# A change to a kernel

A Trainium2 kernel in Tile. Each change is traced through the code before it is run; then its result is given, and at the end why.

## The inputs

From the reference program:

~~~python
D_MODEL = 1024
BATCH = 1
SEQ = 1024
DEPTH = 1
CHUNK = 64
Q_BLOCK = 128
MIX = D_MODEL
W_LRU = MIX // 2
LRU_BLOCKS = 8
LRU_BW = W_LRU // LRU_BLOCKS
LRU_C = 8.0
CONV_A = 4
SB_HEADS = 4
SB_DH = MIX // 4 // SB_HEADS
SB_W = SB_HEADS * SB_DH
DF_HEADS = 4
DF_DV = MIX // 4 // DF_HEADS
DF_DQK = DF_DV // 2
DF_W = DF_HEADS * DF_DV
D_FF = ((8 * D_MODEL // 3 + 255) // 256) * 256
CONV_FF = 3
EPS = 1e-6
IN_SIZES = [W_LRU, W_LRU, SB_W, SB_W, SB_W, DF_W, DF_W, DF_W]
P_IN = sum(IN_SIZES)
kernel_name = 'hybrid_rglru_stickbreak_diffattn_convffn'
_drawn_inputs = setup_inputs
def setup_inputs(seed: int = 0) -> dict:
    key = jax.random.key(seed)
    ks = jax.random.split(key, 24)
    f32 = jnp.float32
    def nrm(k, shape, fan_in):
        return jax.random.normal(k, shape, f32) * (fan_in ** -0.5)
    def gain(k, shape):
        return 1.0 + 0.02 * jax.random.normal(k, shape, f32)
    def small(k, shape):
        return 0.01 * jax.random.normal(k, shape, f32)
    a_c = jax.random.uniform(ks[8], (DEPTH, W_LRU), f32, minval=0.9, maxval=0.999)
    a_base = a_c ** (1.0 / LRU_C)
    return {
        'x': jax.random.normal(ks[0], (BATCH, SEQ, D_MODEL), f32),
        'norm1_g': gain(ks[1], (DEPTH, D_MODEL)),
        'w_in': nrm(ks[2], (DEPTH, D_MODEL, P_IN), D_MODEL),
        'conv_a_w': nrm(ks[3], (DEPTH, CONV_A, W_LRU), CONV_A),
        'conv_a_b': small(ks[4], (DEPTH, W_LRU)),
        'w_rgate': nrm(ks[5], (DEPTH, LRU_BLOCKS, LRU_BW, LRU_BW), LRU_BW),
        'b_rgate': small(ks[6], (DEPTH, W_LRU)),
        'w_igate': nrm(ks[7], (DEPTH, LRU_BLOCKS, LRU_BW, LRU_BW), LRU_BW),
        'b_igate': small(ks[9], (DEPTH, W_LRU)),
        'lru_lambda': jnp.log(a_base) - jnp.log1p(-a_base),
        'lam_q1': 0.1 * jax.random.normal(ks[10], (DEPTH, DF_DQK), f32),
        'lam_k1': 0.1 * jax.random.normal(ks[11], (DEPTH, DF_DQK), f32),
        'lam_q2': 0.1 * jax.random.normal(ks[12], (DEPTH, DF_DQK), f32),
        'lam_k2': 0.1 * jax.random.normal(ks[13], (DEPTH, DF_DQK), f32),
        'subln_g': gain(ks[14], (DEPTH, DF_DV)),
        'w_out': nrm(ks[15], (DEPTH, MIX, D_MODEL), MIX),
        'norm2_g': gain(ks[16], (DEPTH, D_MODEL)),
        'w_ff_up': nrm(ks[17], (DEPTH, D_MODEL, 2 * D_FF), D_MODEL),
        'conv_ff_w': nrm(ks[18], (DEPTH, CONV_FF, 2 * D_FF), CONV_FF),
        'conv_ff_b': small(ks[19], (DEPTH, 2 * D_FF)),
        'w_ff_down': nrm(ks[20], (DEPTH, D_FF, D_MODEL), D_FF),
        'final_g': gain(ks[21], (D_MODEL,)),
    }
def setup_inputs(seed=0):
    import zlib
    import numpy as np
    out = dict(_drawn_inputs(seed))
    spreads = {}
    factors = {'norm1_g': 2.986,
     'b_rgate': 31.432,
     'b_igate': 30.299,
     'lam_q2': 200.0,
     'subln_g': 26.122,
     'norm2_g': 4.36,
     'conv_ff_b': 23.028,
     'final_g': 20.753,
     'conv_a_b': 3.01}
    for name, (base, spread) in spreads.items():
        noise = np.random.default_rng([zlib.crc32(name.encode()), seed]).standard_normal(out[name].shape)
        drawn = base * np.exp(spread * noise) if base else spread * noise
        out[name] = __import__('jax').numpy.asarray(drawn.astype(out[name].dtype))
    for name, factor in factors.items():
        out[name] = (out[name] * factor).astype(out[name].dtype)
    return out
~~~

## The kernel

This version passes the check below.

~~~python
from contextlib import ExitStack, contextmanager
import concourse.bass as bass
import concourse.tile as tile
from concourse import bass_utils, mybir
from concourse.masks import make_identity
from concourse._compat import with_exitstack
F32 = mybir.dt.float32
F32R = mybir.dt.float32r
I32 = mybir.dt.int32
AF = mybir.ActivationFunctionType
ALU = mybir.AluOpType
PSUM = bass.MemoryType.PSUM
DRAM = bass.MemoryType.DRAM
P = 128
S = 1024
D = 1024
KT = D // P
HALF = 512
EPS = 1e-6
D_FF = 2816
NF = D_FF // P
LRU_C = 8.0
DF_SCALE = 32.0 ** -0.5
SB_SCALE = 64.0 ** -0.5
SLOPES = [2.0 ** (-2.0 * (h + 1)) for h in range(4)]
NEG = -1.0e30
LAM_INIT = 0.8 - 0.6 * 1.0
RSQRT_SEED = 0x5F3759DF
LATE = 0
CHORE = 0
FILL_0 = 8.0
FILL_D = 2.6
FILL_S = 2.6
@with_exitstack
def hybrid_trunk(ctx: ExitStack, tc: tile.TileContext, x, norm1_g, w_in, conv_a_w, conv_a_b,
                 w_rgate, b_rgate, w_igate, b_igate, lru_lambda, lam_q1, lam_k1, lam_q2, lam_k2,
                 subln_g, w_out, norm2_g, w_ff_up, conv_ff_w, conv_ff_b, w_ff_down, final_g, out):
    nc = tc.nc
    V, A, G, T = nc.vector, nc.scalar, nc.gpsimd, nc.tensor
    const = ctx.enter_context(tc.tile_pool(name="const", bufs=1))
    small = ctx.enter_context(tc.tile_pool(name="small", bufs=4))
    big = ctx.enter_context(tc.tile_pool(name="big", bufs=6))
    wst = ctx.enter_context(tc.tile_pool(name="wst", bufs=2))
    dram = ctx.enter_context(tc.tile_pool(name="dram", bufs=1, space=DRAM))
    ps2 = ctx.enter_context(tc.tile_pool(name="ps2", bufs=2, space=PSUM))
    bc = ExitStack()
    ps1 = bc.enter_context(tc.tile_pool(name="ps1", bufs=1, space=PSUM))
    def b16(name, shape=(P, 8, HALF)):
        return big.tile(list(shape), F32R, tag="b16", name=name)
    def two_banks(name):
        return ps2.tile([P, S], F32, tag="two", name=name)
    def bank_t(name):
        return ps1.tile([P, HALF], F32, tag="tp", name=name, bufs=2)
    jobs = []
    job_no = {}
    dma_done = [0]
    split_done = [0]
    parts = {}
    raws = {}
    def add_cols(name, w2d, c0):
        job_no[name] = len(jobs)
        jobs.append((name, w2d[:, c0:c0 + P].rearrange("(k p) c -> p k c", p=P), True, None))
    def add_row(name, w2d, k, dst=None):
        job_no[name] = len(jobs)
        jobs.append((name, w2d[k * P:(k + 1) * P, :], False, dst))
    def load_to(n):
        while dma_done[0] < min(n, len(jobs)):
            name, src, cols, _ = jobs[dma_done[0]]
            shape = [P, 8, P] if cols else [P, D]
            raw = wst.tile(shape, F32, tag="wraw", name=f"raw_{name}")
            nc.sync.dma_start(raw, src)
            raws[dma_done[0]] = raw
            dma_done[0] += 1
    def split_to(n):
        load_to(n)
        while split_done[0] < min(n, len(jobs)):
            i = split_done[0]
            name, src, cols, dst = jobs[i]
            shape = [P, 8, P] if cols else [P, D]
            if dst is None:
                hi = wst.tile(shape, F32R, tag="whi", name=f"hi_{name}")
                lo = wst.tile(shape, F32R, tag="wlo", name=f"lo_{name}")
            else:
                hi, lo = dst()
            raw = raws.pop(i)
            A.copy(hi, raw)
            V.tensor_tensor(lo, raw, hi, ALU.subtract)
            parts[name] = (hi, lo)
            split_done[0] += 1
    def weights(name):
        n = job_no[name]
        split_to(n + 1)
        load_to(n + 2)
        return parts.pop(name)
    def ahead(name, more=1):
        n = job_no[name]
        split_to(n + 1 + more)
        load_to(n + 3)
    FT = {}
    for p in range(2):
        FT[f"dk{p}"], FT[f"dq{p}"], FT[f"dv{p}"] = 2048 + P * p, 1792 + P * p, 2304 + P * p
        FT[f"sk{p}"], FT[f"sq{p}"], FT[f"sv{p}"] = 1280 + P * p, 1024 + P * p, 1536 + P * p
    for c in range(4):
        FT[f"xa{c}"], FT[f"ya{c}"] = P * c, 512 + P * c
    first = ["xa0", "ya0", "dk0", "dq0", "dv0"]
    later = ["dk1", "dq1", "dv1", "sk0", "sq0", "sv0", "xa1", "ya1", "sk1", "sq1", "sv1", "xa2",
             "ya2", "xa3", "ya3"]
    for nm in first + later:
        add_cols(nm, w_in[0], FT[nm])
    STREAM = [6, 0, 1, 7]
    KEEP = [4, 2, 3, 5]
    kept = {}
    keep_dst = {}
    for grp in range(4):
        for kt in STREAM:
            add_row(f"wo{grp}_{kt}", w_out[0], kt)
        if grp == 0:
            for kt in KEEP:
                add_row(f"wo{grp}_{kt}", w_out[0], kt, lambda kt=kt: keep_dst["f"](kt))
    NG = NF // 2
    dws = {}
    def down_dst(f):
        g, q = f // 2, f % 2
        if q == 0:
            dws[g] = b16(f"dw_{g}", (P, 2, 2, D))
        return dws[g][:, q, 0, :], dws[g][:, q, 1, :]
    for g in range(NG + 1):
        if g < NG:
            for f in (2 * g, 2 * g + 1):
                add_cols(f"u{f}", w_ff_up[0], f * P)
                add_cols(f"u{NF + f}", w_ff_up[0], (NF + f) * P)
        if g > 0:
            for f in (2 * g - 2, 2 * g - 1):
                add_row(f"wd{f}", w_ff_down[0], f, lambda f=f: down_dst(f))
    ident = const.tile([P, P], F32, name="ident")
    make_identity(nc, ident)
    zero = const.tile([P, P], F32, name="zero")
    bones = const.tile([P, P], F32, name="bones")
    pcol = const.tile([P, 32], F32, name="pcol")
    fcol = const.tile([P, 4 * 44], F32, name="fcol")
    gsub = const.tile([P, 1], F32, name="gsub")
    nlam = const.tile([P, 1], F32, name="nlam")
    spc = const.tile([P, 8], F32, name="spc")
    dfs = const.tile([P, 2], F32, name="dfs")
    caw = lambda k, c: pcol[:, 4 * k + c:4 * k + c + 1]
    cab = lambda c: pcol[:, 16 + c:17 + c]
    brg = lambda c: pcol[:, 20 + c:21 + c]
    big_b = lambda c: pcol[:, 24 + c:25 + c]
    ffw = lambda k, f: fcol[:, 44 * k + f:44 * k + f + 1]
    ffb = lambda f: fcol[:, 132 + f:133 + f]
    def rsqrt_col(ss, scale):
        v = small.tile([P, 1], F32, tag="rv", name="rv")
        y = small.tile([P, 1], F32, tag="ry", name="ry")
        q = small.tile([P, 1], F32, tag="rq", name="rq")
        V.tensor_scalar(v, ss, scale, EPS, ALU.mult, ALU.add)
        A.activation(y, v, AF.Sqrt)
        V.reciprocal(y, y)
        V.scalar_tensor_tensor(q, y, y, v, ALU.mult, ALU.mult)
        V.tensor_scalar(q, q, -0.5, 1.5, ALU.mult, ALU.add)
        V.tensor_tensor(y, y, q, ALU.mult)
        return y
    def rsqrt_bits(ss, n, scale):
        v = small.tile([P, n], F32, tag="bv", name="bv", bufs=2)
        y = small.tile([P, n], F32, tag="by", name="by", bufs=2)
        q = small.tile([P, n], F32, tag="bq", name="bq", bufs=2)
        V.tensor_scalar(v, ss, scale, EPS, ALU.mult, ALU.add)
        V.tensor_scalar(q.bitcast(I32), v.bitcast(I32), 1, None, ALU.logical_shift_right)
        V.tensor_scalar(y.bitcast(I32), q.bitcast(I32), -1, RSQRT_SEED, ALU.mult, ALU.add)
        for _ in range(3):
            V.tensor_tensor(q, y, y, ALU.mult)
            V.tensor_tensor(q, q, v, ALU.mult)
            V.tensor_scalar(q, q, -0.5, 1.5, ALU.mult, ALU.add)
            V.tensor_tensor(y, y, q, ALU.mult)
        return y
    def transpose_split(hn, hh, hl, t):
        q = (t % 4) * P
        for j in range(2):
            ps = bank_t(f"tp_{t}_{j}").rearrange("p (a b) -> p a b", a=4)
            for k in range(4):
                T.transpose(out=ps[:, k, :], in_=hn[:, (4 * j + k) * P:(4 * j + k + 1) * P], identity=ident)
            h = hh[:, 4 * j:4 * j + 4, q:q + P]
            A.copy(h, ps)
            V.tensor_tensor(hl[:, 4 * j:4 * j + 4, q:q + P], ps, h, ALU.subtract)
    def normed(xt, gb, hn, t):
        ss = small.tile([P, 1], F32, tag="ss", name="ss")
        A.activation(hn, xt, AF.Square, accum_out=ss)
        r = rsqrt_col(ss, 1.0 / D)
        V.scalar_tensor_tensor(hn, xt, r, gb, ALU.mult, ALU.mult)
    @contextmanager
    def later_by(n):
        tc.cur_priority += n
        yield
        tc.cur_priority -= n
    qk_dram = {}
    mix_dram = {}
    att_stack = ExitStack()
    att = att_stack.enter_context(tc.tile_pool(name="att", bufs=1))
    def at4(name):
        return att.tile([P, S + 8], F32, tag="at", name=name, bufs=5)
    def lr(name):
        return att.tile([P, S + 8], F32, tag="lr", name=name, bufs=5)
    def c2(name, dt=F32R):
        return att.tile([P, HALF], dt, tag="c2", name=name, bufs=8)
    gb1 = att.tile([P, S], F32, tag="o", name="gb1")
    xts = []
    for t in range(8):
        xt = (lr if t < 5 else at4)(f"x1_{t}")[:, 0:D]
        nc.sync.dma_start(xt, x[0, t * P:(t + 1) * P, :])
        if t == 0:
            nc.sync.dma_start(gb1, norm1_g.broadcast_to([P, D]))
        if t == 3:
            load_to(1)
        if t == 5:
            load_to(2)
        xts.append(xt)
    hTh = [b16("hTh0"), b16("hTh1")]
    hTl = [b16("hTl0"), b16("hTl1")]
    def mm3(ps, hi, lo, k, h, cs):
        T.matmul(ps, lhsT=hi[:, k, :], rhs=hTh[h][:, k, cs], start=(k == 0), stop=False)
        T.matmul(ps, lhsT=hi[:, k, :], rhs=hTl[h][:, k, cs], start=False, stop=False)
        T.matmul(ps, lhsT=lo[:, k, :], rhs=hTh[h][:, k, cs], start=False, stop=(k == KT - 1))
    def setup():
        G.memset(zero, 0.0)
        G.memset(bones, 0.0)
        G.memset(bones[0:64, 0:64], 1.0)
        G.memset(bones[64:128, 64:128], 1.0)
        for h in range(4):
            G.memset(dfs[64 * (h % 2):64 * (h % 2) + 64, h // 2:h // 2 + 1], DF_SCALE / SLOPES[h])
        prow = c2("prow", F32)[0:32, 0:P]
        r0 = 0
        for t, n in ((conv_a_w, 16), (conv_a_b, 4), (b_rgate, 4), (b_igate, 4), (lru_lambda, 4)):
            flat = t.rearrange("a b c -> (a b c)") if len(t.shape) == 3 else t.rearrange("a b -> (a b)")
            nc.sync.dma_start(prow[r0:r0 + n, :], flat.rearrange("(r p) -> r p", p=P))
            r0 += n
        pt = bank_t("pt")
        T.transpose(out=pt[:, 0:32], in_=prow, identity=ident[0:32, 0:32])
        V.tensor_copy(pcol, pt[:, 0:32])
        for hh in range(2):
            nc.sync.dma_start(gsub[64 * hh:64 * hh + 64, :], subln_g.rearrange("a d -> d a"))
        V.tensor_scalar(gsub, gsub, 1.0 - LAM_INIT, None, ALU.mult)
        wk = c2("wk", F32)
        lq = wk[:, 0:128].rearrange("p (a b) -> p a b", a=4)
        for j, t in enumerate((lam_q1, lam_k1, lam_q2, lam_k2)):
            nc.sync.dma_start(lq[:, j, :], t.broadcast_to([P, 32]))
        lprod = wk[:, 128:192].rearrange("p (a b) -> p a b", a=2)
        ls = wk[:, 192:194]
        V.tensor_tensor(lprod, lq[:, 0::2, :], lq[:, 1::2, :], ALU.mult)
        V.tensor_reduce(ls, lprod, mybir.AxisListType.X, ALU.add)
        A.activation(ls, ls, AF.Exp)
        V.tensor_tensor(nlam, ls[:, 1:2], ls[:, 0:1], ALU.subtract)
        V.tensor_scalar(nlam, nlam, -LAM_INIT, None, ALU.add)
        lam = pcol[:, 28:32]
        nl, ab, z, z2, po = (wk[:, 200 + 8 * j:204 + 8 * j] for j in range(5))
        V.tensor_scalar(nl, lam, -1.0, None, ALU.mult)
        V.tensor_tensor(ab, lam, nl, ALU.min)
        A.activation(ab, ab, AF.Exp)
        V.tensor_scalar(z, ab, 2.0, None, ALU.add)
        V.reciprocal(z, z)
        V.tensor_tensor(z, z, ab, ALU.mult)
        V.tensor_tensor(z2, z, z, ALU.mult)
        V.memset(po, 1.0 / 15.0)
        for n in (13, 11, 9, 7, 5, 3, 1):
            V.tensor_tensor(po, po, z2, ALU.mult)
            V.tensor_scalar(po, po, 1.0 / n, None, ALU.add)
        V.tensor_tensor(po, po, z, ALU.mult)
        V.tensor_scalar(po, po, 2.0, None, ALU.mult)
        V.tensor_scalar(nl, nl, 0.0, None, ALU.max)
        V.tensor_tensor(po, po, nl, ALU.add)
        V.tensor_scalar(spc[:, 0:4], po, -LRU_C, None, ALU.mult)
        V.tensor_scalar(spc[:, 4:8], po, LRU_C, None, ALU.mult)
    def setup_ff():
        cfw = conv_ff_w.rearrange("a b (r p) -> (a b r) p", p=P)
        cfb = conv_ff_b.rearrange("a (r p) -> (a r) p", p=P)
        for j in range(2):
            frow = c2(f"frow{j}", F32)[0:88, 0:P]
            if j == 0:
                nc.sync.dma_start(frow, cfw[0:88])
            else:
                nc.sync.dma_start(frow[0:44], cfw[88:132])
                nc.sync.dma_start(frow[44:88], cfb)
            pf = bank_t(f"pf{j}")
            T.transpose(out=pf[:, 0:88], in_=frow, identity=ident[0:88, 0:88])
            V.tensor_copy(fcol[:, 88 * j:88 * j + 88], pf[:, 0:88])
    tab = att.tile([P, S], F32, name="tab")
    def setup_tab():
        tabi = at4("tabi")[:, 0:S].bitcast(I32)
        G.iota(tabi, pattern=[[-1, S]], base=896, channel_multiplier=1)
        V.tensor_copy(tab, tabi)
        V.scalar_tensor_tensor(tab, tab, -1.0, tab, ALU.mult, ALU.min)
        G.memset(tab[0:64, S - 64:S], NEG)
    def spill(key, n, scale):
        feats = P // n
        dt = dram.tile([n, 2, feats, S], F32, name=f"d_{key}")
        qk_dram[key] = dt
        def consume(h, ps):
            cs = slice(h * HALF, (h + 1) * HALF)
            hi = c2(f"sh_{key}_{h}")
            lo = c2(f"sl_{key}_{h}")
            src = ps
            if scale is not None:
                src = c2(f"sf_{key}_{h}", F32)
                A.activation(src, ps, AF.Identity, scale=scale)
            A.copy(hi, src)
            V.tensor_tensor(lo, src, hi, ALU.subtract)
            nc.sync.dma_start(dt[:, 0, :, cs], hi.bitcast(F32))
            nc.sync.dma_start(dt[:, 1, :, cs], lo.bitcast(F32))
        return consume
    vts = {}
    def values(key):
        def consume(h, ps):
            if h == 0:
                vts[key] = att.tile([P, 8, 2, 2, 64], F32R, tag="vt", name=f"v_{key}", bufs=2)
            vt = vts[key]
            sf = c2(f"vf_{key}_{h}", F32)
            A.copy(sf, ps)
            tp = bank_t(f"vp_{key}_{h}")
            tpv = tp.rearrange("p (a b c) -> p a b c", a=4, b=2)
            for tb in range(4):
                T.transpose(out=tp[:, tb * P:(tb + 1) * P], in_=sf[:, tb * P:(tb + 1) * P], identity=ident)
            hi = vt[:, 4 * h:4 * h + 4, :, 0, :]
            A.copy(hi, tpv)
            V.tensor_tensor(vt[:, 4 * h:4 * h + 4, :, 1, :], tpv, hi, ALU.subtract)
        return consume
    lru = {}
    chores = []
    def chore(n=1):
        for _ in range(n):
            if not chores:
                return
            with later_by(CHORE):
                if next(chores[0], "end") == "end":
                    chores.pop(0)
    def branch_x(c):
        def consume(h, ps):
            if h == 0:
                chore(1000)
                lru[c] = {"xa": lr(f"xa_{c}")}
                G.memset(lru[c]["xa"][:, 0:3], 0.0)
            A.copy(lru[c]["xa"][:, 3 + h * HALF:3 + (h + 1) * HALF], ps)
            if h == 1:
                chores.append(recur_gates(c))
        return consume
    def branch_y(c):
        def consume(h, ps):
            if h == 0:
                lru[c]["ya"] = lr(f"ya_{c}")
            A.copy(lru[c]["ya"][:, h * HALF:(h + 1) * HALF], ps)
            if h == 1:
                chores.append(recur_scan(c))
        return consume
    def recur_gates(c):
        st = lru[c]
        xa = st["xa"]
        xc = lr(f"xc_{c}")[:, 0:S]
        A.activation(xc, xa[:, 3:3 + S], AF.Identity, bias=cab(c), scale=caw(3, c))
        yield
        for k in (2, 1, 0):
            V.scalar_tensor_tensor(xc, xa[:, k:k + S], caw(k, c), xc, ALU.mult, ALU.add)
            yield
        wg = []
        for nm, w in (("r", w_rgate), ("i", w_igate)):
            raw = c2(f"g{nm}_{c}", F32)
            G.memset(raw[:, 0:P], 0.0)
            for b in range(2):
                nc.sync.dma_start(raw[64 * b:64 * b + 64, 64 * b:64 * b + 64], w[0, 2 * c + b])
            gh = att.tile([P, P], F32R, tag="gw", name=f"gh{nm}_{c}", bufs=4)
            gl = att.tile([P, P], F32R, tag="gw", name=f"gl{nm}_{c}", bufs=4)
            V.tensor_copy(gh, raw[:, 0:P])
            V.tensor_tensor(gl, raw[:, 0:P], gh, ALU.subtract)
            wg.append((gh, gl))
        st["r"] = lr(f"r_{c}")[:, 0:S]
        st["i"] = lr(f"i_{c}")[:, 0:S]
        for h in range(2):
            cs = slice(h * HALF, (h + 1) * HALF)
            xh = c2(f"xh_{c}_{h}")
            xl = c2(f"xl_{c}_{h}")
            A.copy(xh, xc[:, cs])
            V.tensor_tensor(xl, xc[:, cs], xh, ALU.subtract)
            for nm, (gh, gl), b in (("r", wg[0], brg(c)), ("i", wg[1], big_b(c))):
                gp = bank_t(f"gp{nm}_{c}_{h}")
                T.matmul(gp, lhsT=gh, rhs=xh, start=True, stop=False)
                T.matmul(gp, lhsT=gh, rhs=xl, start=False, stop=False)
                T.matmul(gp, lhsT=gl, rhs=xh, start=False, stop=True)
                A.activation(st[nm][:, cs], gp, AF.Sigmoid, bias=b)
            yield
        V.tensor_tensor(st["i"], st["i"], xc, ALU.mult)
        yield
    def recur_scan(c):
        st = lru[c]
        r, i, ya = st["r"], st["i"], st["ya"][:, 0:S]
        a = lr(f"a_{c}")[:, 0:S]
        th = lr(f"th_{c}")[:, 0:S]
        A.activation(a, r, AF.Exp, scale=spc[:, c:c + 1])
        A.activation(th, r, AF.Tanh, scale=spc[:, 4 + c:5 + c])
        yield
        V.tensor_tensor(r, a, a, ALU.mult)
        V.scalar_tensor_tensor(th, r, 1.0, th, ALU.add, ALU.mult)
        yield
        A.activation(th, th, AF.Sqrt)
        A.activation(ya, ya, AF.Gelu_apprx_tanh)
        yield
        V.tensor_tensor(i, i, th, ALU.mult)
        yield
        V.tensor_tensor_scan(th, a, i, 0.0, ALU.mult, ALU.add)
        yield
        V.tensor_tensor(th, th, ya, ALU.mult)
        yield
        store_mixed(c, th, f"a{c}")
        lru.pop(c)
    def store_mixed(kt, o, name):
        md = dram.tile([2, P, S], F32, name=f"m_{kt}")
        mix_dram[kt] = md
        for h in range(2):
            cs = slice(h * HALF, (h + 1) * HALF)
            hi = c2(f"mh_{name}_{h}")
            lo = c2(f"ml_{name}_{h}")
            A.copy(hi, o[:, cs])
            V.tensor_tensor(lo, o[:, cs], hi, ALU.subtract)
            nc.gpsimd.dma_start(md[0, :, cs], hi.bitcast(F32))
            nc.gpsimd.dma_start(md[1, :, cs], lo.bitcast(F32))
    consumers = {}
    for p in range(2):
        consumers[f"dk{p}"] = spill(f"dk{p}", 4, None)
        consumers[f"dq{p}"] = spill(f"dq{p}", 4, dfs[:, p:p + 1])
        consumers[f"dv{p}"] = values(f"dv{p}")
        consumers[f"sk{p}"] = spill(f"sk{p}", 2, None)
        consumers[f"sq{p}"] = spill(f"sq{p}", 2, None)
        consumers[f"sv{p}"] = values(f"sv{p}")
    for c in range(4):
        consumers[f"xa{c}"] = branch_x(c)
        consumers[f"ya{c}"] = branch_y(c)
    def project(name, early=False):
        hi, lo = weights(name)
        for h in range(2):
            if early:
                ps = two_banks(f"pj_{name}_{h}")[:, 0:HALF]
            else:
                ps = ps1.tile([P, HALF], F32, tag="pj", name=f"pj_{name}_{h}")
            for k in range(KT):
                mm3(ps, hi, lo, k, h, slice(0, HALF))
                if h == 0 and k == 5:
                    ahead(name)
                if k == KT - 1:
                    consumers[name](h, ps)
                yield
    done = set(first)
    def all_projections():
        for nm in later:
            yield from project(nm)
            done.add(nm)
    filler = all_projections()
    debt = [0.0]
    PIECE = 0.65
    def fill(us):
        debt[0] += us
        while debt[0] > 0:
            debt[0] -= PIECE
            with later_by(LATE):
                if next(filler, "end") == "end":
                    debt[0] = 0.0
                    return
    def need(*names):
        while not all(n in done for n in names):
            if next(filler, "end") == "end":
                return
    hn1 = {}
    def norm1(t):
        hn1[t] = at4(f"hn1_{t}")[:, 0:D]
        normed(xts[t], gb1, hn1[t], t)
    norm1(0)
    for t in range(8):
        if t < 7:
            norm1(t + 1)
        transpose_split(hn1[t], hTh[t // 4], hTl[t // 4], t)
    for n, nm in enumerate(first):
        for _ in project(nm, early=True):
            pass
        if n == 0:
            setup()
        if n == 1:
            setup_tab()
    with later_by(LATE):
        setup_ff()
    def scores(ps, W, mms):
        Wr = (W + 255) // 256 * 256
        for c0 in range(0, Wr, 512):
            n = min(512, Wr - c0)
            for m, (l, r) in enumerate(mms):
                T.matmul(ps[:, c0:c0 + n], lhsT=l, rhs=r[:, c0:c0 + n], start=(m == 0), stop=(m == len(mms) - 1))
    stacks = {}
    def load_stack(kind, h):
        p, hh = h // 2, h % 2
        st = b16(f"st_{kind}{h}", (P, 4, S))
        stacks[kind, h] = st
        dqt, dkt = qk_dram[f"{kind}q{p}"], qk_dram[f"{kind}k{p}"]
        if kind == "d":
            for sub in range(2):
                e = 2 * hh + sub
                nc.sync.dma_start(st[:, 2 * sub, :].bitcast(F32),
                                  dqt[e:e + 1].rearrange("a h p t -> a (h p) t").broadcast_to([2, 64, S]))
                for hl in range(2):
                    nc.sync.dma_start(st[64 * hl:64 * hl + 64, 2 * sub + 1, :].bitcast(F32),
                                      dkt[e:e + 1, hl].broadcast_to([2, 32, S]))
        else:
            nc.sync.dma_start(st[:, 0, :].bitcast(F32), dqt[hh:hh + 1].rearrange("a h p t -> (a h p) t"))
            for hl in range(2):
                nc.sync.dma_start(st[:, 1 + hl, :].bitcast(F32), dkt[hh:hh + 1, hl].broadcast_to([2, 64, S]))
    def part_a(kind, h, i, n):
        W = P * (i + 1)
        st = stacks[kind, h]
        if kind == "d":
            mx = small.tile([P, 2], F32, tag="mx", name=f"mx_{h}_{i}")
            sm = small.tile([P, 2], F32, tag="sm", name=f"sm_{h}_{i}")
            es = []
            for sub in range(2):
                ps = two_banks(f"sd_{h}_{i}_{sub}")
                scores(ps, W, [(st[:, 2 * sub, i * P:(i + 1) * P], st[:, 2 * sub + 1, :])])
                e = at4(f"e_{h}_{i}_{sub}")
                V.tensor_tensor_reduce(e[:, 0:W], ps[:, 0:W], tab[:, S - W:S], SLOPES[h], 3.0 * NEG,
                                       ALU.add, ALU.max, mx[:, sub:sub + 1])
                V.tensor_scalar(mx[:, sub:sub + 1], mx[:, sub:sub + 1], -1.0, None, ALU.mult)
                A.activation(e[:, 0:W], e[:, 0:W], AF.Exp, bias=mx[:, sub:sub + 1], accum_out=sm[:, sub:sub + 1])
                es.append(e)
                if sub == 0:
                    yield
            held[n] = (es, sm)
            return
        ps = two_banks(f"ss_{h}_{i}")
        q = st[:, 0, i * P:(i + 1) * P]
        scores(ps, W, [(q, st[:, 1, :]), (q, st[:, 2, :])])
        gam = at4(f"gam_{h}_{i}")
        bet = at4(f"bet_{h}_{i}")
        A.activation(gam[:, 0:W], ps[:, 0:W], AF.Sigmoid, scale=-SB_SCALE)
        A.activation(bet[:, 0:W], ps[:, 0:W], AF.Sigmoid, scale=SB_SCALE)
        for t, fv in ((gam, 1.0), (bet, 0.0)):
            G.affine_select(out=t[:, W - P:W], in_=t[:, W - P:W], pattern=[[-1, P]],
                            compare_op=ALU.is_ge, fill=fv, base=-1, channel_multiplier=1)
        G.memset(gam[:, W:W + 1], 1.0)
        held[n] = (gam, bet)
        yield
    def part_b(kind, h, i, held):
        W = P * (i + 1)
        if kind == "d":
            es, sm = held
            V.reciprocal(sm, sm)
            V.tensor_tensor(sm[:, 1:2], sm[:, 1:2], nlam, ALU.mult)
            V.tensor_scalar(es[1][:, 0:W], es[1][:, 0:W], sm[:, 1:2], None, ALU.mult)
            V.scalar_tensor_tensor(es[0][:, 0:W], es[0][:, 0:W], sm[:, 0:1], es[1][:, 0:W], ALU.mult, ALU.add)
            return es[0]
        gam, bet = held
        V.tensor_tensor_scan(gam[:, 0:W][:, ::-1], gam[:, 0:W][:, ::-1], gam[:, 0:W][:, ::-1],
                             1.0, ALU.mult, ALU.bypass)
        V.tensor_tensor(bet[:, 0:W], bet[:, 0:W], gam[:, 1:W + 1], ALU.mult)
        return bet
    def weighted(ptiles, vt, hh, j, o, name):
        av = ps1.tile([P, 256], F32, tag="av", name=f"av_{name}")
        held = None
        def gather(c, hi, lo):
            for kb in range(2):
                vv = vt[:, 2 * c + kb, hh, :, :].rearrange("p a b -> p (a b)")
                T.matmul(av, lhsT=vv, rhs=hi[:, kb, :], start=(c == 0 and kb == 0), stop=False)
                T.matmul(av, lhsT=vv, rhs=lo[:, kb, :], start=False, stop=(c == j and kb == 1))
        for c in range(j + 1):
            tp = bank_t(f"pt_{name}_{c}").rearrange("p (a b c) -> p a b c", a=2, b=2)
            for kb in range(2):
                for qi in range(2):
                    src = zero if (c == j and kb == 1 and qi == 0) else \
                        ptiles[qi][:, (2 * c + kb) * P:(2 * c + kb + 1) * P]
                    T.transpose(out=tp[:, kb, qi, :], in_=src, identity=ident)
            hi = c2(f"ph_{name}_{c}").rearrange("p (a b) -> p a b", a=2)
            lo = c2(f"pl_{name}_{c}").rearrange("p (a b) -> p a b", a=2)
            tpv = tp.rearrange("p a b c -> p a (b c)")
            A.copy(hi, tpv)
            V.tensor_tensor(lo, tpv, hi, ALU.subtract)
            if held is not None:
                gather(*held)
            held = (c, hi, lo)
            yield
        yield
        gather(*held)
        mine = slice(64 * hh, 64 * hh + 64)
        other = slice(64 - 64 * hh, 128 - 64 * hh)
        sh = c2(f"sh_{name}", F32)
        A.copy(sh[mine, 0:256], av[other])
        V.tensor_tensor(o[mine, 256 * j:256 * j + 256], av[mine], sh[mine, 0:256], ALU.add)
    def sub_norm(p, o):
        ss = bank_t(f"ssq_{p}")
        for c in range(2):
            cs = slice(c * HALF, (c + 1) * HALF)
            sq = c2(f"sq_{p}_{c}", F32)
            A.activation(sq, o[:, cs], AF.Square)
            for b in range(4):
                q = 4 * c + b
                T.matmul(ss[:, 2 * q:2 * q + 2], lhsT=sq[:, b * P:(b + 1) * P], rhs=bones[:, 0:65:64],
                         start=True, stop=True)
        y = rsqrt_bits(ss[:, 0:16], 16, 1.0 / 64)
        yield
        for c in range(2):
            cs = slice(c * HALF, (c + 1) * HALF)
            bc_ = c2(f"bc_{p}_{c}", F32)
            V.tensor_copy(bc_.rearrange("p (q h d) -> p q h d", q=4, h=2),
                          y[:, 8 * c:8 * c + 8].rearrange("p (q h) -> p q h", h=2).unsqueeze(3)
                          .broadcast_to([P, 4, 2, 64]))
            ps = bank_t(f"rb_{p}_{c}")
            for b in range(4):
                T.transpose(out=ps[:, b * P:(b + 1) * P], in_=bc_[:, b * P:(b + 1) * P], identity=ident)
            V.scalar_tensor_tensor(o[:, cs], o[:, cs], gsub, ps, ALU.mult, ALU.mult)
            yield
        store_mixed(6 + p, o, f"d{p}")
    heads = [("d", h) for h in range(4)] + [("s", h) for h in range(4)]
    tiles = [(kind, h, i) for kind, h in heads for i in range(8)]
    outs = {}
    mixed = {}
    late = []
    def load_mixed():
        for g in range(2):
            mixed[g] = (b16(f"mh{g}"), b16(f"ml{g}"))
        for g in range(2):
            for kt in STREAM + KEEP[:-1]:
                if kt in mix_dram:
                    load_mixed_tile(g, kt)
                else:
                    late.append(kt)
    def load_mixed_tile(g, kt):
        mh, ml = mixed[g]
        cs = slice(g * HALF, (g + 1) * HALF)
        nc.sync.dma_start(mh[:, kt, :].bitcast(F32), mix_dram[kt][0, :, cs])
        nc.sync.dma_start(ml[:, kt, :].bitcast(F32), mix_dram[kt][1, :, cs])
    def finish(kind, h, j):
        p = h // 2
        if (kind, h) == ("s", 3):
            cs = slice(256 * j, 256 * j + 256)
            mh, ml = mixed[j // 2]
            ms = slice((j % 2) * 256, (j % 2) * 256 + 256)
            A.copy(mh[:, 5, ms], outs[kind, p][:, cs])
            V.tensor_tensor(ml[:, 5, ms], outs[kind, p][:, cs], mh[:, 5, ms], ALU.subtract)
        elif j == 3 and h % 2 == 1:
            if kind == "d":
                extra.append(sub_norm(p, outs[kind, p]))
            else:
                store_mixed(4 + p, outs[kind, p], f"s{p}")
    load_stack("d", 0)
    load_stack("d", 1)
    held = {}
    probs = {}
    pending = None
    extra = []
    def drain(gen):
        for _ in gen:
            pass
    def tile_a(n):
        if n >= len(tiles):
            return
        kind, h, i = tiles[n]
        yield from part_a(kind, h, i, n)
    fill(FILL_0)
    drain(tile_a(0))
    for n, (kind, h, i) in enumerate(tiles):
        p, hh, j = h // 2, h % 2, i // 2
        if n + 1 < len(tiles):
            k2, h2, i2 = tiles[n + 1]
            if i2 == 0:
                need(f"{k2}k{h2 // 2}", f"{k2}q{h2 // 2}", f"{k2}v{h2 // 2}")
                if (k2, h2) not in stacks:
                    load_stack(k2, h2)
            if i2 == 4:
                hn_ = heads.index((k2, h2)) + 1
                if hn_ < 8 and heads[hn_] not in stacks:
                    k3, h3 = heads[hn_]
                    need(f"{k3}k{h3 // 2}", f"{k3}q{h3 // 2}")
                    load_stack(k3, h3)
        if (kind, h, i) == ("s", 3, 2):
            need(*later)
            chore(1000)
            load_mixed()
        if i == 0 and hh == 0:
            outs[kind, p] = None
        pieces = []
        if pending is not None:
            gen, fin_args, nst = pending
            if i % 2 == 0:
                pieces += [gen] * ((nst + 1) // 2)
            else:
                pieces += [gen] * (nst // 2 + 1)
        if extra:
            pieces = [extra[0]] * 4 + pieces
        nxt = tile_a(n + 1)
        sched = []
        k = len(pieces)
        sched += pieces[:k // 2] + ["b"] + [nxt] + pieces[k // 2:] + [nxt, nxt]
        r = (FILL_D if kind == "d" else FILL_S) * (0.5 + 0.5 * (i + 1) / 4.5) / len(sched)
        chore(2)
        for pc_ in sched:
            if pc_ == "b":
                probs[i % 2] = part_b(kind, h, i, held.pop(n))
            elif next(pc_, "end") == "end":
                if extra and pc_ is extra[0]:
                    extra.pop(0)
                continue
            fill(r)
        if i % 2 == 1:
            if pending is not None:
                gen, fin_args, _ = pending
                drain(gen)
                finish(*fin_args)
            if outs[kind, p] is None:
                outs[kind, p] = att.tile([P, S], F32, tag="o", name=f"o_{kind}{p}")
            pending = (weighted([probs[0], probs[1]], vts[f"{kind}v{p}"], hh, j, outs[kind, p], f"{kind}{h}_{j}"),
                       (kind, h, j), j + 2)
    while next(filler, "end") != "end":
        pass
    gen, fin_args, _ = pending
    drain(gen)
    finish(*fin_args)
    for g in range(2):
        for kt in STREAM + KEEP[:-1]:
            if kt in late:
                load_mixed_tile(g, kt)
    att_stack.close()
    fin = ctx.enter_context(tc.tile_pool(name="fin", bufs=1))
    acc = [fin.tile([P, D], F32, name=f"acc_{t}") for t in range(8)]
    tmp_stack = ExitStack()
    tmp = tmp_stack.enter_context(tc.tile_pool(name="tmpc", bufs=1))
    keep_dst["f"] = lambda kt: (tmp.tile([P, D], F32R, name=f"kh_{kt}"), tmp.tile([P, D], F32R, name=f"kl_{kt}"))
    gb2 = tmp.tile([P, D], F32, name="gb2")
    nc.sync.dma_start(gb2, norm2_g.broadcast_to([P, D]))
    h2h, h2l = [None, None], [None, None]
    hns = {}
    def norm2(t):
        hn = tmp.tile([P, D], F32, tag="hn", name=f"hn2_{t}", bufs=2)
        normed(acc[t], gb2, hn, t)
        hns[t] = hn
    def norm2_t(t):
        if t % 4 == 0:
            h2h[t // 4], h2l[t // 4] = b16(f"h2h{t // 4}"), b16(f"h2l{t // 4}")
        transpose_split(hns.pop(t), h2h[t // 4], h2l[t // 4], t)
    for grp in range(4):
        toks = (2 * grp, 2 * grp + 1)
        pss = {t: two_banks(f"oc_{t}") for t in toks}
        for ki, kt in enumerate(STREAM + KEEP):
            if kt in kept:
                hi, lo = kept[kt]
            else:
                nm = f"wo{grp}_{kt}"
                hi, lo = weights(nm)
                ahead(nm)
                if kt in KEEP:
                    kept[kt] = (hi, lo)
            for t in toks:
                mh, ml = mixed[t // 4]
                tsl = slice((t % 4) * P, (t % 4 + 1) * P)
                for n in range(2):
                    ns = slice(n * HALF, (n + 1) * HALF)
                    T.matmul(pss[t][:, ns], lhsT=mh[:, kt, tsl], rhs=hi[:, ns], start=(ki == 0), stop=False)
                    T.matmul(pss[t][:, ns], lhsT=mh[:, kt, tsl], rhs=lo[:, ns], start=False, stop=False)
                    T.matmul(pss[t][:, ns], lhsT=ml[:, kt, tsl], rhs=hi[:, ns], start=False, stop=(ki == 7))
            if ki == 1:
                for t in toks:
                    nc.sync.dma_start(acc[t], x[0, t * P:(t + 1) * P, :])
            if ki == 3 and grp > 0:
                for t in (2 * grp - 2, 2 * grp - 1):
                    norm2_t(t)
        for t in toks:
            V.tensor_tensor(acc[t], acc[t], pss[t], ALU.add)
            norm2(t)
    def up_half(ps, hi, lo, h):
        for k in range(KT):
            hs = slice(h * HALF, (h + 1) * HALF)
            T.matmul(ps[:, hs], lhsT=hi[:, k, :], rhs=h2h[h][:, k, :], start=(k == 0), stop=False)
            T.matmul(ps[:, hs], lhsT=hi[:, k, :], rhs=h2l[h][:, k, :], start=False, stop=False)
            T.matmul(ps[:, hs], lhsT=lo[:, k, :], rhs=h2h[h][:, k, :], start=False, stop=(k == KT - 1))
    wa = weights("u0")
    pa = two_banks("up_0")
    up_half(pa, *wa, 0)
    ahead("u0")
    wb = weights(f"u{NF}")
    pb_ = two_banks(f"up_{NF}")
    up_half(pb_, *wb, 0)
    for t in (6, 7):
        norm2_t(t)
    up_half(pa, *wa, 1)
    up_half(pb_, *wb, 1)
    ahead(f"u{NF}")
    tmp_stack.close()
    bc.close()
    ff = ctx.enter_context(tc.tile_pool(name="ff", bufs=1))
    psd = ctx.enter_context(tc.tile_pool(name="psd", bufs=2, space=PSUM))
    early = {0: pa, NF: pb_}
    def up(f):
        if f in early:
            ps = early.pop(f)
        else:
            hi, lo = weights(f"u{f}")
            ps = two_banks(f"up_{f}")
            up_half(ps, hi, lo, 0)
            ahead(f"u{f}", 2 if (f >= NF and f % 2 == 1 and f > NF + 1) else 1)
            up_half(ps, hi, lo, 1)
        cv = ff.tile([P, S], F32, tag="cv", name=f"cv_{f}", bufs=4)
        A.activation(cv, ps, AF.Identity, bias=ffb(f), scale=ffw(2, f))
        for k in (1, 0):
            d = 2 - k
            V.scalar_tensor_tensor(cv[:, d:], ps[:, 0:S - d], ffw(k, f), cv[:, d:], ALU.mult, ALU.add)
        return cv
    def gated(f):
        ga = up(f)
        A.activation(ga, ga, AF.Silu)
        va = up(NF + f)
        V.tensor_tensor(va, va, ga, ALU.mult)
        gh = ff.tile([P, S], F32R, tag="g", name=f"gh_{f}", bufs=6)
        gl = ff.tile([P, S], F32R, tag="g", name=f"gl_{f}", bufs=6)
        A.copy(gh, va)
        V.tensor_tensor(gl, va, gh, ALU.subtract)
        return gh, gl
    gfin = ff.tile([P, D], F32, name="gfin")
    nc.sync.dma_start(gfin, final_g.rearrange("(a d) -> a d", a=1).broadcast_to([P, D]))
    def down(g, gs, last):
        for q in range(2):
            weights(f"wd{2 * g + q}")
        dw = dws.pop(g)
        for t in range(8):
            ts_ = slice(t * P, (t + 1) * P)
            ps = psd.tile([P, D], F32, tag="dn", name=f"dn_{g}_{t}")
            for n in range(2):
                ns = slice(n * HALF, (n + 1) * HALF)
                for q in range(2):
                    gh, gl = gs[q]
                    T.matmul(ps[:, ns], lhsT=gh[:, ts_], rhs=dw[:, q, 0, ns], start=(q == 0), stop=False)
                    T.matmul(ps[:, ns], lhsT=gh[:, ts_], rhs=dw[:, q, 1, ns], start=False, stop=False)
                    T.matmul(ps[:, ns], lhsT=gl[:, ts_], rhs=dw[:, q, 0, ns], start=False, stop=(q == 1))
            V.tensor_tensor(acc[t], acc[t], ps, ALU.add)
            if t == 4 and not last:
                ahead(f"wd{2 * g + 1}")
            if last:
                ss = small.tile([P, 1], F32, tag="ss", name="ss")
                o = ff.tile([P, D], F32, tag="cv", name=f"o_{t}", bufs=4)
                A.activation(o, acc[t], AF.Square, accum_out=ss)
                r = rsqrt_col(ss, 1.0 / D)
                V.scalar_tensor_tensor(o, acc[t], r, gfin, ALU.mult, ALU.mult)
                nc.sync.dma_start(out[0, t * P:(t + 1) * P, :], o)
    prev = None
    for g in range(NG):
        gs = [gated(f) for f in (2 * g, 2 * g + 1)]
        if prev is not None:
            down(*prev, False)
        prev = (g, gs)
    down(*prev, True)
_INS = ['x', 'norm1_g', 'w_in', 'conv_a_w', 'conv_a_b', 'w_rgate', 'b_rgate', 'w_igate', 'b_igate',
        'lru_lambda', 'lam_q1', 'lam_k1', 'lam_q2', 'lam_k2', 'subln_g', 'w_out', 'norm2_g',
        'w_ff_up', 'conv_ff_w', 'conv_ff_b', 'w_ff_down', 'final_g']
_OUTS = [((1, 1024, 1024), 'float32')]
def kernel(**inputs):
    import numpy as _np
    import concourse.bacc as _bacc
    import concourse.tile as _tile
    from concourse import mybir as _mybir
    from concourse.bass_utils import run_bass_kernel_spmd as _run
    nc = _bacc.Bacc("TRN2", target_bir_lowering=False, num_devices=1)
    arrays, args = {}, []
    for name in _INS:
        a = _np.ascontiguousarray(inputs[name])
        arrays[f"in_{name}_dram"] = a
        args.append(nc.dram_tensor(f"in_{name}_dram", a.shape, _mybir.dt.from_np(a.dtype), kind="ExternalInput").ap())
    for i, (shape, dtype) in enumerate(_OUTS):
        dt = _mybir.dt.from_np(_np.dtype(dtype))
        args.append(nc.dram_tensor(f"out_{i}_dram", shape, dt, kind="ExternalOutput").ap())
    with _tile.TileContext(nc) as tc:
        hybrid_trunk(tc, *args)
    r = _run(nc, [arrays], core_ids=[0])
    return r.results[0]["out_0_dram"]
~~~

## The check

Each version is built for the chip and then run in the instruction-level simulator with its race detector on. The run must end, and the outputs must be finite and agree with the reference within bounds. A version can fail by a data race, a semaphore race, a deadlock, NaN or inf, wrong values, a read of memory that it has not written, or a refusal by the build. The simulator fills memory that was never written with NaN and refuses most reads of bytes that still belong to an earlier tile. Tile gives a tile its slot at its first write; tiles of one tag take their slots in the order in which the code first writes them, while other ready work may be reordered; a deadlock over slots is found when the kernel is built. The race detector takes semaphore waits and drains, with what follows from them, as order. Queue order serves between TensorE's matmuls and transposes, except in the row-tile case below; on another engine it does not order a compute instruction's write after an earlier compute instruction's read, whatever the distance. It also counts as data races, when nothing orders them, two engines on one PSUM bank and 32-partition quadrant, reads included; two matmuls from different row tiles of one tiling mode into one bank and quadrant; and two Pool instructions in which different Q7 cores both read or both write the same 16 partitions, the cores being counted from each operand's start partition. A wait on an engine's compute instruction covers its earlier compute instructions. Most reads of SBUF or PSUM bytes last written under another tensor's name are refused, padding included.

## Change 1, to the kernel above

~~~diff
--- before.py
+++ after.py
@@ -29,8 +29,7 @@
 LATE = 0
 CHORE = 0
 FILL_0 = 8.0
-FILL_D = 2.6
-FILL_S = 2.6
+FILL = (3.6, 3.6, 3.6, 3.6, 3.5, 3.5, 2.6, 1.0)
 @with_exitstack
 def hybrid_trunk(ctx: ExitStack, tc: tile.TileContext, x, norm1_g, w_in, conv_a_w, conv_a_b,
                  w_rgate, b_rgate, w_igate, b_igate, lru_lambda, lam_q1, lam_k1, lam_q2, lam_k2,
@@ -102,9 +101,9 @@
         FT[f"sk{p}"], FT[f"sq{p}"], FT[f"sv{p}"] = 1280 + P * p, 1024 + P * p, 1536 + P * p
     for c in range(4):
         FT[f"xa{c}"], FT[f"ya{c}"] = P * c, 512 + P * c
-    first = ["xa0", "ya0", "dk0", "dq0", "dv0"]
-    later = ["dk1", "dq1", "dv1", "sk0", "sq0", "sv0", "xa1", "ya1", "sk1", "sq1", "sv1", "xa2",
-             "ya2", "xa3", "ya3"]
+    first = ["dk0", "dq0", "dv0"]
+    later = ["xa0", "ya0", "dk1", "dq1", "dv1", "xa1", "ya1", "sk0", "sq0", "sv0", "xa2", "ya2",
+             "sk1", "sq1", "sv1", "xa3", "ya3"]
     for nm in first + later:
         add_cols(nm, w_in[0], FT[nm])
     STREAM = [6, 0, 1, 7]
@@ -148,12 +147,16 @@
     big_b = lambda c: pcol[:, 24 + c:25 + c]
     ffw = lambda k, f: fcol[:, 44 * k + f:44 * k + f + 1]
     ffb = lambda f: fcol[:, 132 + f:133 + f]
-    def rsqrt_col(ss, scale):
+    def rsqrt_start(xt, sq, scale):
+        ss = small.tile([P, 1], F32, tag="ss", name="ss")
+        A.activation(sq, xt, AF.Square, accum_out=ss)
         v = small.tile([P, 1], F32, tag="rv", name="rv")
         y = small.tile([P, 1], F32, tag="ry", name="ry")
-        q = small.tile([P, 1], F32, tag="rq", name="rq")
         V.tensor_scalar(v, ss, scale, EPS, ALU.mult, ALU.add)
         A.activation(y, v, AF.Sqrt)
+        return v, y
+    def rsqrt_end(v, y):
+        q = small.tile([P, 1], F32, tag="rq", name="rq")
         V.reciprocal(y, y)
         V.scalar_tensor_tensor(q, y, y, v, ALU.mult, ALU.mult)
         V.tensor_scalar(q, q, -0.5, 1.5, ALU.mult, ALU.add)
@@ -182,9 +185,7 @@
             A.copy(h, ps)
             V.tensor_tensor(hl[:, 4 * j:4 * j + 4, q:q + P], ps, h, ALU.subtract)
     def normed(xt, gb, hn, t):
-        ss = small.tile([P, 1], F32, tag="ss", name="ss")
-        A.activation(hn, xt, AF.Square, accum_out=ss)
-        r = rsqrt_col(ss, 1.0 / D)
+        r = rsqrt_end(*rsqrt_start(xt, hn, 1.0 / D))
         V.scalar_tensor_tensor(hn, xt, r, gb, ALU.mult, ALU.mult)
     @contextmanager
     def later_by(n):
@@ -431,9 +432,11 @@
         consumers[f"ya{c}"] = branch_y(c)
     def project(name, early=False):
         hi, lo = weights(name)
+        if early:
+            both = two_banks(f"pj_{name}")
         for h in range(2):
             if early:
-                ps = two_banks(f"pj_{name}_{h}")[:, 0:HALF]
+                ps = both[:, h * HALF:(h + 1) * HALF]
             else:
                 ps = ps1.tile([P, HALF], F32, tag="pj", name=f"pj_{name}_{h}")
             for k in range(KT):
@@ -443,6 +446,16 @@
                 if k == KT - 1:
                     consumers[name](h, ps)
                 yield
+    def start_pair(n0, n1):
+        w = [weights(n0), weights(n1)]
+        ps = [two_banks(f"pj_{n0}"), two_banks(f"pj_{n1}")]
+        for h in range(2):
+            for i, nm in enumerate((n0, n1)):
+                for k in range(KT):
+                    mm3(ps[i][:, h * HALF:(h + 1) * HALF], *w[i], k, h, slice(0, HALF))
+                consumers[nm](h, ps[i][:, h * HALF:(h + 1) * HALF])
+            if h == 0:
+                ahead(n1)
     done = set(first)
     def all_projections():
         for nm in later:
@@ -464,21 +477,26 @@
             if next(filler, "end") == "end":
                 return
     hn1 = {}
-    def norm1(t):
-        hn1[t] = at4(f"hn1_{t}")[:, 0:D]
-        normed(xts[t], gb1, hn1[t], t)
-    norm1(0)
-    for t in range(8):
-        if t < 7:
-            norm1(t + 1)
-        transpose_split(hn1[t], hTh[t // 4], hTl[t // 4], t)
-    for n, nm in enumerate(first):
-        for _ in project(nm, early=True):
-            pass
-        if n == 0:
-            setup()
-        if n == 1:
-            setup_tab()
+    with tc.manual_schedule(engines={nc.scalar.engine, nc.vector.engine}):
+        s1 = {}
+        for t in range(10):
+            if t < 8:
+                hn1[t] = at4(f"hn1_{t}")[:, 0:D]
+                s1[t] = rsqrt_start(xts[t], hn1[t], 1.0 / D)
+            if 1 <= t < 9:
+                r = rsqrt_end(*s1.pop(t - 1))
+                V.scalar_tensor_tensor(hn1[t - 1], xts[t - 1], r, gb1, ALU.mult, ALU.mult)
+            if t >= 2:
+                transpose_split(hn1[t - 2], hTh[(t - 2) // 4], hTl[(t - 2) // 4], t - 2)
+            if t == 4:
+                split_to(1)
+            if t == 5:
+                split_to(2)
+    start_pair(first[0], first[1])
+    for _ in project(first[2], early=True):
+        pass
+    setup()
+    setup_tab()
     with later_by(LATE):
         setup_ff()
     def scores(ps, W, mms):
@@ -688,7 +706,7 @@
         sched = []
         k = len(pieces)
         sched += pieces[:k // 2] + ["b"] + [nxt] + pieces[k // 2:] + [nxt, nxt]
-        r = (FILL_D if kind == "d" else FILL_S) * (0.5 + 0.5 * (i + 1) / 4.5) / len(sched)
+        r = FILL[min(n // 8, 7)] * (0.5 + 0.5 * (i + 1) / 4.5) / len(sched)
         chore(2)
         for pc_ in sched:
             if pc_ == "b":
@@ -831,10 +849,8 @@
             if t == 4 and not last:
                 ahead(f"wd{2 * g + 1}")
             if last:
-                ss = small.tile([P, 1], F32, tag="ss", name="ss")
                 o = ff.tile([P, D], F32, tag="cv", name=f"o_{t}", bufs=4)
-                A.activation(o, acc[t], AF.Square, accum_out=ss)
-                r = rsqrt_col(ss, 1.0 / D)
+                r = rsqrt_end(*rsqrt_start(acc[t], o, 1.0 / D))
                 V.scalar_tensor_tensor(o, acc[t], r, gfin, ALU.mult, ALU.mult)
                 nc.sync.dma_start(out[0, t * P:(t + 1) * P, :], o)
     prev = None
~~~

### Trace

1. Diff order.
 - `FILL` tuple replaces `FILL_D`/`FILL_S`; used only in `r`.
 - `first` shrinks to `dk0, dq0, dv0`; `xa0, ya0` go to `later`, reordered. Job numbers shift.
 - `rsqrt_col` becomes `rsqrt_start` (tags `ss`, `rv`, `ry`) and `rsqrt_end` (tag `rq`); `normed` and the last `down` use them.
 - `project(early=True)` takes one two-bank PSUM tile and slices both halves.
 - `start_pair` is new: two weight pairs and two `two` tiles live at once, with `ahead(n1)` between halves.
 - The norm1 loop becomes a three-stage pipeline under `tc.manual_schedule` on Scalar and Vector, with `split_to(1)` and `split_to(2)` inside.
 - `setup()` and `setup_tab()` now follow all three first projections.
 - `FILL[min(n // 8, 7)]` in the tile loop.

2. `FILL` index: n runs 0 to 63, so n // 8 runs 0 to 7; eight entries, in range. `FILL_0` stays and is still used. No remaining line names `FILL_D` or `FILL_S`. This alters only how much filler work goes between tiles.

3. Pipeline slots, tag `at`, bufs=5. `xts[5..7]` take three slots by DMA, so `hn1_0` and `hn1_1` take the other two. Trip t=2 emits the Square into `hn1_2` before `transpose_split(hn1[0], ...)`. Can Scalar, with its order fixed, wait for ever? The slot of `hn1_0` needs its eight transposes. Those need the `scalar_tensor_tensor` of `hn1_0`, emitted at t=1, and two `tp` banks, both free. TensorE is not in the `engines` set, so the transposes may run while Scalar waits.
 Middle trip t=4: the Square into `hn1_4` needs the transposes of `hn1_2`. Those need `rsqrt_end` of 2, emitted at t=3, and banks released by the copies and subtractions of `transpose_split` 1, also emitted at t=3. All stand earlier on both engines. Last trips: t=7 has the same distance; t=8 and t=9 start nothing and only drain. No cycle appears.

4. Small tiles in the pipeline: at most two of each `ss`, `rv`, `ry` are live against four slots. `s1.pop(t - 1)` at t=1 takes the entry made at t=0; at t=8 it takes entry 7. Each column is written by `rsqrt_start` before `rsqrt_end` reads it. `normed` and the last `down` compose the two in the old sequence, so norm2 and the final norm keep their arithmetic.

5. Weights: `split_to(1)` at t=4 uses raw 0, loaded by `load_to(1)` during the x loads; `split_to(2)` at t=5 uses raw 1. These are `dk0` and `dq0` under the new job order. `weights("dk0")` then finds its parts; `weights("dq0")` calls `load_to(3)`, and raw 2 reuses the slot of raw 0, already split. This closes.

6. `ahead(n1)` in `start_pair`: n = 1, so `split_to(3)` writes `hi_dv0` under tag `whi`, bufs=2, while `hi_dk0` and `hi_dq0` hold both slots and are needed again at h=1. Does this lock? The h=1 matmuls of `dk0` need only `hTh[1]`, `hTl[1]`, the weights and an already allocated PSUM tile; nothing there depends on `dv0`. The copy stands outside the manual block, so other ready Scalar work may pass it, and the slot comes back when the `dk0` matmuls end. No cycle from the printed lines.

7. PSUM in `start_pair`: `ps[0]` and `ps[1]` take both `two` slots, four banks. h=0 uses the first bank of each tile, h=1 the second, so each accumulation group with `start=(k == 0)` owns its bank; the Trainium skill's PSUM page says such a start clears the written-bits of the whole bank on its quadrants, and here that touches no other group. The third projection waits for a freed `two` tile, released by the consumers of `dk0`.

8. What do the consumers called from `start_pair` read? `consumers["dk0"]` is `spill("dk0", 4, None)`: only the PSUM slice. `consumers["dq0"]` is `spill("dq0", 4, dfs[:, 0:1])`, which runs `A.activation(src, ps, AF.Identity, scale=scale)`. So the Scalar instruction reads `dfs[:, 0:1]` on 128 partitions as its scale.
 Who writes `dfs`? The only writer is in `setup()`: `G.memset(dfs[64 * (h % 2):64 * (h % 2) + 64, h // 2:h // 2 + 1], DF_SCALE / SLOPES[h])`. Its allocation, `dfs = const.tile([P, 2], ...)`, writes nothing.

9. Order before the change: `first` was `xa0, ya0, dk0, dq0, dv0`, and `setup()` ran after n == 0, that is after `xa0`; the memset preceded the `dq0` consumer by three projections. After it: `start_pair(first[0], first[1])` traces `dk0` and `dq0` at h=0 and h=1, then `dv0`, and only then `setup()`. The activations of `dq0`, both halves, are traced before any write of `dfs`.

10. Could Tile move the memset ahead? Dependencies come from the traced access history. A write traced after a read becomes a write-after-read, so the memset must wait for the activations; it cannot feed them. The tile gets its slot at its first write, and at the read there has been none. No hunk moves the `dfs` line, and no other line inside or before the new block touches `dfs`.

11. Other users of the late `setup()`: `pcol`, `spc` and `brg`/`cab` are read in `recur_gates` and `recur_scan`, which enter through `later` after `setup()`. `bones` and `zero` are read in `sub_norm` and `weighted`; `nlam` in `part_b`; `tab` in `part_a`. All come after. `consumers["dv0"]` uses only `ident`, made early. Only `dfs` is read too soon.

12. `later` order: each `ya{c}` follows its `xa{c}`, `branch_x` drains chores first, and `need` names `dk1`, `dq1`, `sk*` and `sv*`, all still in `later`. No further fault there.

13. Weighing: the slot waits of steps 3 and 6 resolve. The read of `dfs` in the `dq0` spill before its only write is certain on every schedule and is met in the first projections. The likeliest report is a read of memory never written. The forecast is a failure by an unwritten read.

Verdict before the run: it reads memory that it has not written, or goes out of bounds (chance of passing: 3 in 100).

### Result

The version read memory that it had not written, or went out of bounds.

~~~text
RuntimeError: Attempt to read data for sbuf tensor dfs_87 (id: 14) accessed memory that's uninitialized
~~~

## Trying a fix

Step 8 found it: the message's `dfs_87` is the `dfs` tile that the `dq0` activation reads as scale. Its four memsets sit in `setup()`, now behind `start_pair`. They must be traced before that call; the rest of `setup()` may stay late, as step 11 lists.

~~~diff
--- before.py
+++ after.py
@@ -226,6 +226,4 @@
         G.memset(bones[0:64, 0:64], 1.0)
         G.memset(bones[64:128, 64:128], 1.0)
-        for h in range(4):
-            G.memset(dfs[64 * (h % 2):64 * (h % 2) + 64, h // 2:h // 2 + 1], DF_SCALE / SLOPES[h])
         prow = c2("prow", F32)[0:32, 0:P]
         r0 = 0
@@ -493,4 +491,6 @@
             if t == 5:
                 split_to(2)
+    for h in range(4):
+        G.memset(dfs[64 * (h % 2):64 * (h % 2) + 64, h // 2:h // 2 + 1], DF_SCALE / SLOPES[h])
     start_pair(first[0], first[1])
     for _ in project(first[2], early=True):
~~~

The four memsets cover both columns on all 128 partitions, and each `dfs` read now depends on them. They write disjoint bytes of a tile in a `bufs=1` pool and take no new slot, so the slot order that already built is unchanged. The remaining risk is a race or wrong value later in the run, hidden by the early stop; no printed line suggests one, so a pass is likely. Chance of passing: 88 in 100.

The patched version passed the check.

The run confirms that the moved loop closes the read and that no second fault was hidden in the simulated run; it was not run on a chip. This is a cure: the values of `dfs` are in place when the scale is read. The pairing, the pipeline and the rest of `setup()` stay as the change put them, and nothing is given up. Directly after the `dfs` declaration would serve as well.

## Why change 1 failed

The rule is that a write traced after a read can at most be held behind it. An allocation supplies no bytes, so the first write of a constant must be traced before its first reader.

In the kernel before the change, `setup()` ran at `n == 0`, after `xa0`, with the projections `ya0` and `dk0` still to come before `dq0`; that placing protected the read.

A chip would be harmed: by the code, the scale operand would hold whatever bytes lay in SBUF, so the scaled queries would be wrong.

The trace in hindsight. The forecast was right, in the first of the two forms that step 13 named. Step 8 decided it by finding the reader and the sole writer of `dfs`; steps 9 and 10 fixed the order. The count in step 9 is off: only two projections, `ya0` and `dk0`, stood between `setup()` and `dq0`, and three is reached only by counting `dq0` itself; the order that it argues from stands.

Step 11 holds: of the constant tiles written in `setup()`, only `dfs` is read before that call. The read of `lam = pcol[:, 28:32]`, which serves `spc`, stands inside `setup()` after the write of `pcol`.

The slot arguments of steps 3 and 6 are borne out: the patched version leaves those lines unchanged, was built and ran to the end.

To carry over. When a change reorders calls so that a consumer is traced before a set-up function, list every tile that the consumer reads, be it as scale, bias or any other operand, and check that the bytes read are first written earlier in trace order.
